# A change to a kernel

A Trainium2 kernel in raw Bass. Each change is traced through the code before it is run; then its result is given, and at the end why.

## The inputs

From the reference program:

~~~python
D_MODEL = 1024
BATCH = 1
SEQ = 512
DEPTH = 1
D_INNER = 2 * D_MODEL
D_ATTN = D_INNER // 2
D_SSM = D_INNER - D_ATTN
SB_HEAD_DIM = 64
SB_HEADS = D_ATTN // SB_HEAD_DIM
SSM_HEAD_DIM = 64
SSM_HEADS = D_SSM // SSM_HEAD_DIM
SSM_GROUPS = 2
SSM_STATE = 128
CONV_WIDTH = 4
SSD_CHUNK = 128
Q_BLOCK = 128
NORM_EPS = 1e-6
D_XBC = D_SSM + 2 * SSM_GROUPS * SSM_STATE
D_PROJ = 4 * D_ATTN + D_XBC + SSM_HEADS + D_SSM
DT_MIN = 1e-3
DT_MAX = 1e-1
DEPTH_2 = 2
ROPE_THETA = 500000.0
D_FF = 4 * D_MODEL
N_EVEN = (DEPTH_2 + 1) // 2
N_ODD = DEPTH_2 // 2
A_HEADS = 8
A_HEAD_DIM = 64
A_WIDTH = A_HEADS * A_HEAD_DIM
A_ROT_DIM = A_HEAD_DIM // 4
IDX_HEADS = 16
IDX_DIM = 64
TOPK_MAX = 256
B_GROUPS = 8
B_GROUP_DIM = 64
B_WIDTH = B_GROUPS * B_GROUP_DIM
CONV_WIDTH_2 = 3
EVEN_COLS = (A_WIDTH, A_WIDTH, A_WIDTH,
             IDX_HEADS * IDX_DIM, IDX_DIM, IDX_HEADS,
             B_WIDTH, B_WIDTH, B_WIDTH)
EVEN_IN_WIDTH = sum(EVEN_COLS)
EVEN_OUT_WIDTH = A_WIDTH + B_WIDTH
def setup_inputs(seed=0):
    out = dict(first_inputs(seed))
    for name, value in second_inputs(seed + 1).items():
        if name != "x":
            out[name + "_2"] = value
    return out
def setup_inputs(seed=0):
    import zlib
    import numpy as np
    out = dict(_drawn_inputs(seed))
    spreads = {}
    factors = {'conv_b': 4.149,
     'norm_mix_post_2': 3.173,
     'norm_ffn_pre_2': 3.345,
     'norm_ffn_post_2': 3.465,
     'odd_q_norm_2': 8.0,
     'odd_kv_norm_2': 4.819}
    for name, (base, spread) in spreads.items():
        noise = np.random.default_rng([zlib.crc32(name.encode()), seed]).standard_normal(out[name].shape)
        drawn = base * np.exp(spread * noise) if base else spread * noise
        out[name] = jnp.asarray(drawn.astype(out[name].dtype))
    for name, factor in factors.items():
        out[name] = (out[name] * factor).astype(out[name].dtype)
    return out
~~~

## The kernel

This version passes the check below. Parts that the changes do not touch are left out, as marked.

~~~python
import math
from contextlib import ExitStack
import concourse.bass as bass
from concourse import mybir
F32 = mybir.dt.float32
F32R = mybir.dt.float32r
I32 = mybir.dt.int32
ACT = mybir.ActivationFunctionType
ALU = mybir.AluOpType
AX = mybir.AxisListType.X
P = 128
SEQ = 512
DM = 1024
TT = SEQ // P
KT = DM // P
UNIT = 2048
NEG = -1e30
DROPPED = -3e38
CHOSEN = -2e38
EPS = 1e-6
H1 = 16
HD = 64
GROUPS = 2
HG = H1 // GROUPS
XBC_T = 12
A_H = 8
TOPK = 128
C_H = 16
C_QK = 96
C_NOPE = 64
Q_RANK = 384
KV_RANK = 256
THETA = 500000.0
N_PARAMS = 12
ROUNDER = 1.5 * 2.0 ** 23
TWO_PI = [6.28125, 1014 / 2.0 ** 19, 2 * math.pi - 6.28125 - 1014 / 2.0 ** 19]
PI_BELOW = 3.1415925
CLAMP = 20.0
IDX_AT = {1: 0, 2: 256, 3: 640}
def phase_table():
    def rounds(n):
        return [n] * 4, [n, n, n, 0]
# ... lines 43 to 59 left out
def transpose_table():
    rows = [("params", 2, 0), ("h", 8, 1), ("scan", 10, 0), ("y_attn", 8, 1), ("y_ssm", 8, 1), ("mix0", 8, 1),
            ("qi", 8, 0), ("ki", 1, 0), ("qk", 8, 0), ("attn", 4, 1), ("ffn0", 8, 1), ("mix1", 8, 1),
            ("cq", 3, 1), ("ckv", 2, 1), ("heads", 2 * C_H, 0), ("lat", 8, 1), ("ffn1", 8, 1)]
    n, split, table = 0, 0, {}
    for name, groups, is_split in rows:
        table[name] = (n, split)
        n += groups
        split += groups * is_split
    return table
def build_program(nc, x, c, w_ada, b_ada, norm_in_gain, w_in, conv_w, conv_b, dt_bias, a_log, d_skip,
# ... lines 71 to 74 left out
    PH = phase_table()
    TR = transpose_table()
    ctx = ExitStack()
    sems = {}
    def S(name):
        if name not in sems:
            sems[name] = ctx.enter_context(nc.semaphore(name))
        return sems[name]
    cursor = [(nc.sbuf_base + 63) // 64 * 64]
    place = {}
    def at(name, shape, dtype=F32, offset=None):
        size = 4
        for n in shape[1:]:
            size *= n
        if offset is None:
            offset = cursor[0]
            cursor[0] += (size + 31) // 32 * 32
        place[name] = offset
        return nc.alloc_sbuf_tensor_at(name, shape, dtype, offset=offset)
# ... lines 94 to 127 left out
    KB = 1024
    def arena(name, shape, kb, dtype=F32):
        return at(name, shape, dtype, offset=A0 + int(kb * KB))
# ... lines 131 to 206 left out
    PDT = ctx.enter_context(nc.psum_tensor("PDT", [P, 4, SEQ], F32))
    PM = ctx.enter_context(nc.psum_tensor("PM", [P, 4, SEQ], F32))
    PD = [PDT[:, b, :] for b in range(4)]
    PX = [PM, PDT]
# ... lines 211 to 213 left out
    ADA_SLOTS = [at(f"w_ada{n}", [P, UNIT], offset=o) for n, o in enumerate(ada_places)]
    ADA_COLUMNS = [DM, DM + 512, 0, 512, 2 * DM, 2 * DM + 512]
    C_C, C_CW, C_CB, C_SBG, C_SSG = 0, 8, 56, 68, 76
    C_QN, C_KN, C_CW2 = 0, 3, 5
    ROWS_A, ROWS_B = 84, 17
    SB_CHUNKS = [[(1, 0), (3, 384)], [(2, 0)], [(0, 0)]]
    SB_FIRST = [0, 512, 768]
    SB_WIDE = [512, 256, 512]
    SB_AT = {1: (0, 0), 3: (0, 384), 2: (1, 0), 0: (2, 0)}
    QB_AT = {3: (0, 0), 2: (1, 0), 0: (1, 384), 1: (2, 0)}
    QB_FIRST = {3: 0, 2: 512, 0: 896, 1: 1024}
    def kmajor(w):
        return w.rearrange("(k p) n -> p k n", p=P)
# ... lines 227 to 232 left out
    def wview(t, kn, n):
        return t[:, 0:kn * n].rearrange("p (k n) -> p k n", k=kn)
    def fl(ap):
        return ap.bitcast(F32)
    def loop(eng, n, body):
        if n == 1:
            body(0)
        else:
            with eng.Fori(0, n) as i:
                body(i)
    def dyn(t, i, b):
        return t[:, bass.ds(i * 4 + b, 1), :]
    def phase_done(eng, name):
        names = list(PH)
        after = PH[names[names.index(name) + 1]][1]
        for b in range(4):
            if after[b] > PH[name][1][b]:
                eng.wait_ge(S(f"bank_free{b}"), after[b])
    def full_wait(eng, name, b, r, unit):
        if b < 3:
            eng.wait_ge(S(f"bank_full{b}"), r + (PH[name][2][b] + 1))
        else:
            eng.wait_ge(S("w_used"), unit + 1)
    def pieces(name, rounds):
        return [(name, r, h, b) for r in range(rounds) for h in range(2) for b in range(4)]
    SB_PIECES = pieces("xbc", 3) + pieces("z_ssm", 2) + [("dt", 0, 0, 3)] + pieces("z_attn", 1)
    SCAN_PIECES = pieces("wout_a", 2)
    def k_tile(name, h):
        return 4 * (1 - h if name == "wo2" else h)
    INDEX_PIECES = pieces("qk2", 2)
    dt_head = SB_PIECES.index(("dt", 0, 0, 3)) // 3
    assert SB_PIECES.index(("dt", 0, 0, 3)) % 3 < 2
    def step_pieces(n):
        return SCAN_PIECES[(3 * n + 1) // 2:(3 * n + 4) // 2]
    NORM_ORDER = [("A", 0), ("A", 1), ("B", 0), ("A", 2), ("B", 1), ("A", 3), ("B", 2), ("C", 0), ("B", 3),
                  ("C", 1), ("C", 2), ("C", 3)]
    FIRST_ORDER = [("first", 0), ("first", 1), ("A", 0), ("first", 2), ("A", 1), ("B", 0), ("first", 3), ("A", 2),
                   ("B", 1), ("A", 3), ("B", 2), ("C", 0), ("B", 3), ("C", 1), ("C", 2), ("C", 3)]
    def rotation(view, heads, half, c, s, tmp):
        n = TT * heads * half
        shape = [P, TT, heads, half]
        cb = c[:, :, :].unsqueeze(2).to_broadcast(shape)
        sb = s[:, :, :].unsqueeze(2).to_broadcast(shape)
        x1, x2 = view[:, :, :, 0:half], view[:, :, :, half:2 * half]
        t = [tmp[:, j, 0:n].rearrange("p (a h d) -> p a h d", a=TT, h=heads) for j in range(4)]
        return [(t[0], x1, cb, ALU.mult), (t[1], x2, sb, ALU.mult), (t[2], x2, cb, ALU.mult),
                (t[3], x1, sb, ALU.mult), (x1, t[0], t[1], ALU.subtract), (x2, t[2], t[3], ALU.add)]
    block = ctx.enter_context(nc.Block())
    @block.sync
    def _(sp):
        def load(dst, src, sem="params"):
            sp.dma_start(dst, src).then_inc(S(sem), 16)
        def unit(u, par, kn, n, src):
            if not isinstance(u, int) or u >= 2:
                sp.wait_ge(S("w_split"), u - 1)
            sp.dma_start(wview(wraw[par], kn, n), src).then_inc(S(f"w_loaded{par}"), 16)
        def columns(name, w, n_chunks, c0, k0=0):
            u0 = PH[name][0]
            def body(i):
                cc = c0 + i * 512 if isinstance(i, int) else sp.snap(i * 512 + c0)
                for h in range(2):
                    par = (u0 + h) % 2
                    unit(i * 2 + (u0 + h), par, 4, 512,
                         w[:, k0 + 4 * h:k0 + 4 * h + 4, bass.ds(cc, 512)])
            loop(sp, n_chunks, body)
        def mlp(name, j):
            u0 = PH[name][0]
            def up(i, d):
                cc = i * 1024 + 512 * d if isinstance(i, int) else sp.snap(i * 1024 + 512 * d)
                return [w1_v[j][:, 4 * h:4 * h + 4, bass.ds(cc, 512)] for h in range(2)]
            def down(i, d):
                kk = i * 8 + 4 * d if isinstance(i, int) else sp.snap(i * 8 + 4 * d)
                return [w2_v[j][:, bass.ds(kk, 4), 512 * h:512 * h + 512] for h in range(2)]
            def four(i, first, srcs):
                for n, s in enumerate(srcs):
                    unit(i * 8 + (u0 + first + n), (u0 + first + n) % 2, 4, 512, s)
            four(0, 0, up(0, 0))
# ... lines 310 to 318 left out
        def ada(first, end):
            for n in range(first, end):
                cc = ADA_COLUMNS[n // 2]
                load(wview(ADA_SLOTS[n], 4, 512), w_ada_v[:, 4 * (n % 2):4 * (n % 2) + 4, cc:cc + 512],
                     f"ada_loaded{n}")
# ... lines 324 to 370 left out
        u0 = PH["gates"][0]
        for i, cc in enumerate((2640 + 512, 2640 + 1024, 2640)):
            for h in range(2):
                unit(u0 + 2 * i + h, (u0 + h) % 2, 4, 512, w_even_v[:, 4 * h:4 * h + 4, cc:cc + 512])
# ... lines 375 to 411 left out
    def _(pe):
        mm = nc.tensor.matmul
        def bank_wait(name, b, r):
            pe.wait_ge(S(f"bank_free{b}"), r + PH[name][1][b])
        def unit_wait(u):
            pe.wait_ge(S("w_split"), u + 1)
        def tm(bank, n, act, k0, ws, kn, nn, c0, start, stop, t):
            hi, lo = act
            wh, wl = wview(whi[ws], kn, nn), wview(wlo[ws], kn, nn)
            for k in range(kn):
                sth, stl = hi[:, k0 + k, t * P:t * P + P], lo[:, k0 + k, t * P:t * P + P]
                mm(bank, sth, wh[:, k, c0:c0 + n], start=start and k == 0, stop=False)
                mm(bank, sth, wl[:, k, c0:c0 + n], start=False, stop=False)
                last = mm(bank, stl, wh[:, k, c0:c0 + n], start=False, stop=stop and k == kn - 1)
            return last
        def fm(bank, act, k0, ws, f, start, stop):
            hi, lo = act
            wh, wl = wview(whi[ws], 4, 512), wview(wlo[ws], 4, 512)
            for k in range(4):
                sth, stl = wh[:, k, f * P:f * P + P], wl[:, k, f * P:f * P + P]
                mm(bank, sth, hi[:, k0 + k, :], start=start and k == 0, stop=False)
                mm(bank, sth, lo[:, k0 + k, :], start=False, stop=False)
                last = mm(bank, stl, hi[:, k0 + k, :], start=False, stop=stop and k == 3)
            return last
        def full(last, b):
            last.then_inc(S("w_used" if b == 3 else f"bank_full{b}"), 1)
# ... lines 438 to 453 left out
        def chunks(name, n, feature_major):
            loop(pe, n, lambda i: two_units(name, 0, i, i, 2, feature_major))
        def transposes(name, nk, src, first=0):
            for k in range(first, nk):
                n = TR[name][0] + k
                pe.wait_ge(S("tr_read"), max(TR[name][0], n - 3))
                for t in range(TT):
                    last = nc.tensor.transpose(PM[:, k % 4, t * P:t * P + P], src(t, k), ident[:, :])
                last.then_inc(S("tr_done"), 1)
        def tile_transposes(name, first=0, end=TT):
            for n in range(2 * first, 2 * end):
                t, q = n // 2, n % 2
                pe.wait_ge(S(f"{name}_made"), t + 1)
                pe.wait_ge(S("tr_read"), max(TR[name][0], TR[name][0] + n - 3))
                for k in range(4):
                    last = nc.tensor.transpose(PM[:, n % 4, k * P:k * P + P],
                                               xn[:, t, (4 * q + k) * P:(4 * q + k + 1) * P], ident[:, :])
                last.then_inc(S("tr_done"), 1)
# ... lines 472 to 482 left out
                    if h == 1:
                        full(last, b)
                    elif b < 2:
                        tile_transposes(tiles, b + 2, b + 3)
                if h == 0:
                    last.then_inc(S("w_used"), 1)
        def transposed(name, nk):
            pe.wait_ge(S("tr_read"), TR[name][0] + nk)
        def mlp(name, layer):
            u0 = PH[name][0]
            def up(first, r, i):
                two_units(name, first, r, i, 8, True)
            def down(par, first, r, i, m):
                pe.wait_ge(S("hidden_ready"), m * 4 + (32 * layer + 4))
                for h in range(2):
                    unit_wait(i * 8 + (u0 + first + h))
                    for b in range(4):
                        bank_wait(name, b, r + h)
                        full(tm(PD[b], 512, (mh_hi[par], mh_lo[par]), 0, (u0 + first + h) % 2, 4, 512,
                                0, True, True, b), b)
            up(0, 0, 0)
            with pe.Fori(0, 3) as i:
                up(2, i * 6 + 1, i)
                down(0, 4, i * 6 + 2, i, i * 2)
                up(6, i * 6 + 4, i)
                down(1, 8, i * 6 + 5, i, i * 2 + 1)
            up(2, 19, 3)
            down(0, 4, 20, 3, 6)
            down(1, 6, 22, 3, 7)
        pe.wait_ge(S("masks"), 1)
        pe.wait_ge(S("params_c"), 16)
        nc.tensor.transpose(PM[:, 3, 0:8], prm_a[0:8, :], ident[0:8, 0:8]).then_inc(S("tr_done"), 1)
        pe.wait_ge(S("c_ready"), 1)
        for n in range(12):
            j = n // 2
            pe.wait_ge(S(f"ada_loaded{n}"), 16)
            if n in (8, 10):
                bank_wait("ada_g", j - 4, 0)
            w = wview(ADA_SLOTS[n], 4, 512)
            for k in range(4):
                last = mm(PD[j % 4], silu_c[:, 4 * (n % 2) + k, :], w[:, k, :], start=n % 2 == 0 and k == 0,
                          stop=n % 2 == 1 and k == 3)
            last.then_inc(S("ada_used"), 1)
        pe.wait_ge(S("params"), 16 * N_PARAMS)
        nc.tensor.transpose(PM[:, 2, 0:ROWS_A], prm_a[0:ROWS_A, :], ident[0:ROWS_A, 0:ROWS_A])
        nc.tensor.transpose(PM[:, 2, P:P + ROWS_B], prm_b[0:ROWS_B, :], ident[0:ROWS_B, 0:ROWS_B]).then_inc(S("tr_done"), 1)
        pe.wait_ge(S("h_made"), TT)
        transposes("h", 8, lambda t, k: xn[:, t, k * P:k * P + P])
        transposed("h", 8)
        chunks("q", 2, True)
        chunks("k", 2, True)
        chunks("v", 2, False)
        def sb_scores(h):
            p0, ft = HD * (h % 2), h // 2
            for n, blocks in enumerate(SB_CHUNKS):
                if h:
                    pe.wait_ge(S("sb_weights"), 3 * (h - 1) + n + 1)
                for m, (s, c0) in enumerate(blocks):
                    w = SEQ - s * P
                    mm(PM[:, n, c0:c0 + w], kt[p0:p0 + HD, ft, s * P:s * P + P], qt[p0:p0 + HD, ft, s * P:SEQ],
                       start=m == 0, stop=False, skip_group_check=True)
                    last = mm(PM[:, n, c0:c0 + P], identr[:, :], mask_t[:, :], start=False, stop=False,
                              skip_group_check=True)
                last.then_inc(S("sb_z"), 1)
        def sb_tails(h):
            for n, blocks in enumerate(SB_CHUNKS):
                pe.wait_ge(S("sb_split"), 3 * h + max(n + 1, 2))
                for m, (s, c0) in enumerate(blocks):
                    for j in range(s, TT):
                        cj, cc = SB_AT[j]
                        a = SB_FIRST[cj] + cc
                        w = SEQ - j * P
                        st = neg_ge if j == s else neg_one
                        o = PM[:, n, c0 + (j - s) * P:c0 + (j - s) * P + w]
                        for part in (sb_hi, sb_lo):
                            last = mm(o, st[:, :], part[:, a:a + w], start=False,
                                      stop=m == len(blocks) - 1 and j == TT - 1 and part is sb_lo,
                                      skip_group_check=True)
                last.then_inc(S("sb_tail"), 1)
        def sb_values(h):
            if h >= 2:
                pe.wait_ge(S("sb_out"), h - 1)
            pe.wait_ge(S("sb_weights"), 3 * h + 3)
            for t in range(TT):
                for s in range(t + 1):
                    cj, cc = SB_AT[s]
                    a = SB_FIRST[cj] + cc + (t - s) * P
                    last = mm(PM[:, 3, (h % 2) * 256 + t * HD:(h % 2) * 256 + t * HD + HD], sb_w[:, a:a + P],
                              vo[:, s, h * HD:h * HD + HD], start=s == 0, stop=s == t)
            last.then_inc(S("sb_pv"), 1)
        for name in ("q", "k", "v"):
            phase_done(pe, name)
        def narrow(name, n):
            u = PH[name][0]
            unit_wait(u)
            bank_wait(name, 3, 0)
            wh, wl = wview(whi[u % 2], KT, n), wview(wlo[u % 2], KT, n)
            for k in range(KT):
                mm(PD[3][0:n, :], wh[:, k, :], hhi[:, k, :], start=k == 0, stop=False)
                mm(PD[3][0:n, :], wh[:, k, :], hlo[:, k, :], start=False, stop=False)
                last = mm(PD[3][0:n, :], wl[:, k, :], hhi[:, k, :], start=False, stop=k == KT - 1)
            last.then_inc(S("w_used"), 1)
        def turn_narrow(name, n, bank):
            pe.wait_ge(S("bank_free3"), PH[name][1][3] + 1)
            for t in range(TT):
                last = nc.tensor.transpose(bank[:, n * t:n * t + n], tall[0:n, t * P:t * P + P], ident[0:n, 0:n])
            last.then_inc(S(f"{name}_turned"), 1)
        def piece(name, r, h, b):
            u = PH[name][0] + 2 * r + h
            if name == "dt":
                narrow("dt", H1)
                return
            if b == 0:
                unit_wait(u)
            if h == 0:
                bank_wait(name, b, r)
            if name in ("xbc", "gates"):
                last = fm(PD[b], (hhi, hlo), 4 * h, u % 2, b, h == 0, h == 1)
            else:
                last = tm(PD[b], 512, (hhi, hlo), k_tile(name, h), u % 2, 4, 512, 0, h == 0, h == 1, b)
            if h == 1:
                full(last, b)
            elif b == 3:
                last.then_inc(S("w_used"), 1)
        for h in range(H1):
            sb_scores(h)
            if h:
                sb_values(h - 1)
            piece(*SB_PIECES[3 * h])
            piece(*SB_PIECES[3 * h + 1])
            sb_tails(h)
            piece(*SB_PIECES[3 * h + 2])
            if h == dt_head:
                turn_narrow("dt", H1, PD[3])
        sb_values(H1 - 1)
        for p in SB_PIECES[3 * H1:]:
            piece(*p)
        pe.wait_ge(S("conv_sum"), XBC_T)
        pe.wait_ge(S("sb_weights"), 3 * H1)
        pe.wait_ge(S("sb_out"), H1)
        gate_pieces = pieces("z_attn", 2)[8:]
        k0 = 0
        for p, k1 in zip(gate_pieces, (2, 4, 5, 7, 8, 9, 10)):
            piece(*p)
            if k1 == 9:
                pe.wait_ge(S("conv_done"), 2)
            transposes("scan", k1, lambda t, k: xbc[:, k, t * P:t * P + P], k0)
            k0 = k1
        transposed("scan", 10)
        pe.wait_ge(S("conv_done"), 4)
        pe.wait_ge(S("ld_made"), 1)
        mm(PM[:, 3, 0:64], tri_le[:, :], dts[:, 1, :], start=True, stop=True)
        mm(PM[:, 3, 64:128], tri_gt[:, :], dts[:, 1, :], start=True, stop=True)
        mm(PM[:, 3, 128:192], ones[:, :], dts[:, 1, :], start=True, stop=True).then_inc(S("scan_cum"), 1)
        for g in range(GROUPS):
            for t in range(TT):
                last = mm(PM[:, g, t * P:t * P + P], xbc[:, 8 + g, t * P:t * P + P], xbc[:, 10 + g, t * P:t * P + P],
                          start=True, stop=True)
        last.then_inc(S("scan_cb"), 1)
        piece(*gate_pieces[7])
        pe.wait_ge(S("cum_read"), 1)
        for half in range(2):
            pe.wait_ge(S("y_attn_made"), TT * (half + 1))
            transposes("y_attn", 4 * half + 4, lambda t, k: vo[:, t, k * P:k * P + P], 4 * half)
        transposed("y_attn", 8)
        def segment(n):
            t, g = n // 2, n % 2
            pe.wait_ge(S("ldm_made"), t + 1)
            if n:
                pe.wait_ge(S("scan_dec"), n)
            for h in range(HG):
                last = mm(PM[:, h // 4, (h % 4) * P:(h % 4) * P + P], ldm[:, g * HG + h, :], tri_le[:, :],
                          start=True, stop=True)
            last.then_inc(S("scan_seg"), 1)
        pe.wait_ge(S("scan_exps"), 1)
        segment(0)
        for n in range(2 * TT):
            t, g = n // 2, n % 2
            first, *rest = step_pieces(n)
            piece(*first)
            if t:
                pe.wait_ge(S("hst_made"), min(n, 2 * (TT - 1)))
                if n == 2 * TT - 1:
                    pe.wait_ge(S("off_read"), n - 2)
                mm(PM[:, 3, :], xbc[:, 10 + g, t * P:t * P + P], hst[:, g * 512:g * 512 + 512],
                   start=True, stop=True).then_inc(S("scan_off"), 1)
            for p in rest:
                piece(*p)
            pe.wait_ge(S("scan_m"), n + 1)
            if n:
# ... lines 673 to 687 left out
        for p in SCAN_PIECES[3 * TT:]:
            piece(*p)
        pe.wait_ge(S("y_ssm_made"), TT)
        transposes("y_ssm", 8, lambda t, k: yt[:, t, k * P:k * P + P])
# ... lines 692 to 703 left out
        for h in range(H1):
            p0 = HD * (h % 2)
            for t in range(1, TT):
                if h:
                    pe.wait_ge(S("idx_relu"), 3 * (h - 1) + t)
                mm(PM[:, t - 1, 0:(t + 1) * P], qit[p0:p0 + HD, h // 2, t * P:t * P + P],
                   kit[p0:p0 + HD, 0:(t + 1) * P], start=True, stop=True).then_inc(S("idx_dots"), 1)
            piece(*INDEX_PIECES[h])
        two_units("v2", 0, 0, 0, 2, False)
        chunks("gates", 2, True)
        for k, p in enumerate(pieces("gates", 3)[16:]):
            piece(*p)
            pe.wait_ge(S("qk_roped"), 1)
            transposes("qk", k + 1, lambda t, k: qk_tm[:, t, k * P:k * P + P], k)
        transposed("qk", 8)
        def logits(n, q, k, bias):
            X = PX[n % 2]
            for t in (3, 2, 0, 1):
                b, c0 = QB_AT[t]
                w = (t + 1) * P
                mm(X[:, b, c0:c0 + w], q(t), k(w), start=t != 0, stop=False, skip_group_check=True)
                bw = bias(t)
                last = mm(X[:, b, c0 + w - bw.shape[1]:c0 + w], identr[:, :], bw, start=False, stop=t != 2,
                          skip_group_check=True)
                if t != 2:
                    last.then_inc(S("att_logits"), 1)
        def probs_taken(n):
            pe.wait_ge(S("probs_s"), n)
            pe.wait_ge(S("probs_v"), n)
        def turn_probs(n, p):
            X = PX[n % 2]
            pe.wait_ge(S("att_exps"), 4 * n + 4)
            at_block = 0
            for t in (3, 2, 0, 1):
                for j in range(t + 1):
                    last = nc.tensor.transpose(X[:, at_block // 4, (at_block % 4) * P:(at_block % 4) * P + P],
                                               p[n % 2][:, QB_FIRST[t] + j * P:QB_FIRST[t] + j * P + P], ident[:, :])
                    at_block += 1
            last.then_inc(S("att_turned"), 1)
        def values(n, pt, v):
            c0 = 256 * (n % 2)
            probs_taken(n + 1)
            if n:
                pe.wait_ge(S("att_out"), n)
            for t in range(TT):
                for j in range(t + 1):
                    a = QB_FIRST[t] + j * P
                    last = mm(PM[:, 3, c0 + t * HD:c0 + t * HD + HD], pt[n % 2][:, a:a + P], v(j),
                              start=j == 0, stop=j == t)
            last.then_inc(S("att_pv"), 1)
# ... lines 754 to 767 left out
        wo2 = pieces("wo2", 1)
        piece(*wo2[0])
        pe.wait_ge(S("att_out"), A_H)
        for n in range(3):
            transposes("attn", n + 1 + n // 2, lambda t, k: v2[:, t, k * P:k * P + P], n)
            piece(*wo2[n + 1])
        transposed("attn", 4)
        for p in wo2[4:]:
            piece(*p)
        two_units("wo2", 2, 1, 0, 2, False)
        tile_transposes("ffn0")
# ... lines 779 to 806 left out
        def turn_qk(h, m):
            pe.wait_ge(S("tr_read"), TR["heads"][0] + 2 * h + m)
            for t in range(TT):
                src = k_tm[:, t, h, :] if m else q_tm[:, t, h * C_QK:h * C_QK + C_QK]
                last = nc.tensor.transpose(PDT[0:C_QK, 3, t * P:t * P + P], src, ident[:, :])
            last.then_inc(S("tr_done"), 1)
# ... lines 813 to 838 left out
    def _(act):
        def hi(i, base, stride):
            if isinstance(i, int):
                i, base = 0, i * stride + base
                if base >= PH["end"][0]:
                    return
            act.wait_ge(S(f"w_loaded{base % 2}"), i * (8 * stride) + 16 * (base // 2 + 1))
            if base >= 2:
                act.wait_ge(S("w_used"), i * stride + (base - 1))
            nc.scalar.activation(whi[base % 2][:, :], wraw[base % 2][:, :], ACT.Copy).then_inc(S("w_hi"), 1)
        def rounds(name, n, dst=None, func=ACT.Copy, scale=1.0, unrolled=False):
            u0 = PH[name][0]
            def body(i):
                hi(i, u0 + 1, 2)
                hi(i, u0 + 2, 2)
                for b in range(4):
                    if dst is not None:
                        full_wait(act, name, b, i, i * 2 + (u0 + 1))
                        nc.scalar.activation(dst(i, b), PD[b], func, scale=scale).then_inc(S(f"bank_free{b}"), 1)
# ... lines 858 to 862 left out
        def split_tiles(name, nk, gain, k0, after):
            act.wait_ge(S("w_used"), PH[after][0])
            for k in range(nk):
                act.wait_ge(S("tr_done"), TR[name][0] + k + 1)
                nc.scalar.activation(hhi[:, k0 + k, :], PM[:, k % 4, :], ACT.Copy, scale=gain(k))\
                    .then_inc(S("tr_hi"), 1)
        def copy_tiles(name, nk, dst, scale=lambda k: 1.0, func=ACT.Copy, first=0):
            for k in range(first, nk):
                act.wait_ge(S("tr_done"), TR[name][0] + k + 1)
                nc.scalar.activation(dst(k), PM[:, k % 4, :], func, scale=scale(k))\
                    .then_inc(S("tr_read"), 1)
        n_squares = [0]
        n_logs = [0]
        def square(src, total):
            n = n_squares[0]
            if n >= 2:
                act.wait_ge(S("squares"), n - 1)
            nc.scalar.activation(junk[:, n % 2, 0:src.shape[1]], src, ACT.Square, accum_out=total)\
                .then_inc(S("squares"), 1)
            n_squares[0] += 1
        def inverse_rms(s, t, src, d=DM, first_half=False):
            square(src, stat[:, s, t:t + 1])
            act.wait_ge(S("squares"), n_squares[0])
            nc.scalar.activation(stat[:, s, t:t + 1], stat[:, s, t:t + 1], ACT.Ln, scale=1.0 / d,
                                 bias=stat0[:, s, t:t + 1] if first_half else eps[:, :]).then_inc(S("logs"), 1)
            n_logs[0] += 1
            act.wait_ge(S("logs"), n_logs[0])
            nc.scalar.activation(rstd[:, s, t:t + 1], stat[:, s, t:t + 1], ACT.Exp, scale=-0.5)\
                .then_inc(S(f"rms{s}"), 1)
        def half_square(s, t, src):
            square(src, stat0[:, s, t:t + 1])
            act.wait_ge(S("squares"), n_squares[0])
            nc.scalar.activation(stat0[:, s, t:t + 1], stat0[:, s, t:t + 1], ACT.Identity, scale=1.0 / DM,
                                 bias=eps[:, :]).then_inc(S("logs"), 1)
            n_logs[0] += 1
        def norm_tiles(s, result, x_ready, name, after, early=None):
# ... lines 899 to 915 left out
        def output_layer(name, s, m):
            u0 = PH[name][0]
            hi(0, u0 + 2, 0)
            for b in range(4):
                full_wait(act, name, b, 0, u0 + 1)
                half_square(s, b, PD[b])
                nc.scalar.activation(m[:, b, 0:512], PD[b], ACT.Copy).then_inc(S(f"bank_free{b}"), 1)
            hi(0, u0 + 3, 0)
            hi(0, u0 + 4, 0)
        def second_half(name):
            def result(t):
                full_wait(act, name, t, 1, PH[name][0] + 3)
                return PD[t]
            return result
        def mlp(name, layer):
# ... lines 931 to 935 left out
                def relu(b):
                    full_wait(act, name, b, r, i * 8 + (u0 + first + 1))
                    if b >= 2:
                        act.wait_ge(S("hidden_ready"), base + (b - 1))
                    nc.scalar.activation(mh_r[:, b % 2, :], PD[b], ACT.Relu).then_inc(S(f"bank_free{b}"), 1)
                def part(b):
                    act.wait_ge(S("hidden_sq"), base + (b + 1))
                    nc.scalar.activation(mh_hi[MPAR[first]][:, b, :], mh_r[:, b % 2, :], ACT.Copy)\
                        .then_inc(S("hidden_hi"), 1)
# ... lines 945 to 954 left out
            def down(first, i):
                hi(i, u0 + first + 1, 8)
                hi(i, u0 + first + 2, 8)
            MPAR = {0: 0, 2: 1, 6: 0}
# ... lines 959 to 967 left out
        def mlp_sums(name, s):
            for h in range(2):
                def result(t):
                    act.wait_ge(S(f"bank_free{t}"), PH[name][1][t] + 23 + h)
                    return mixm[:, t, 512 * h:512 * h + 512]
                if h == 0:
                    for t in range(TT):
                        half_square(s, t, result(t))
            return result
# ... lines 977 to 990 left out
        def sb_head(h):
# ... lines 992 to 999 left out
            for n in range(3):
                a = slice(SB_FIRST[n], SB_FIRST[n] + SB_WIDE[n])
                act.wait_ge(S("sb_softplus"), 3 * h + n + 1)
                nc.scalar.activation(sb_hi[:, a], sb_l[:, a], ACT.Copy).then_inc(S("sb_high"), 1)
            after_piece(*SB_PIECES[3 * h])
            after_piece(*SB_PIECES[3 * h + 1])
            if h:
                act.wait_ge(S("sb_pv"), h)
            for n in range(3):
                a = slice(SB_FIRST[n], SB_FIRST[n] + SB_WIDE[n])
                act.wait_ge(S("sb_tail"), 3 * h + n + 1)
                nc.scalar.activation(sb_w[:, a], PM[:, n, 0:SB_WIDE[n]], ACT.Exp).then_inc(S("sb_weights"), 1)
            after_piece(*SB_PIECES[3 * h + 2])
        def after_piece(name, r, h, b):
            u = PH[name][0] + 2 * r + h
# ... lines 1015 to 1039 left out
        hi(0, u0 + 3, 0)
        act.wait_ge(S("sb_out"), H1)
        for t in range(TT):
            inverse_rms(1, t, vo[:, t, :])
# ... lines 1044 to 1047 left out
        def turned_scan(first, end):
            copy_tiles("scan", min(end, 8), lambda k: yt[:, :, k * P:k * P + P], func=ACT.Silu, first=first)
            copy_tiles("scan", end, lambda k: b_tm[:, :, (k - 8) * P:(k - 7) * P], first=max(first, 8))
        def scan_gate(t):
            nc.scalar.activation(zs[:, t, :], zs[:, t, :], ACT.Silu).then_inc(S("zs_silu"), 1)
# ... lines 1053 to 1098 left out
        def second_sum(t):
            act.wait_ge(S("x2_made"), TT + t + 1)
            return xres[:, t, 512:DM]
# ... lines 1102 to 1122 left out
        hi(0, PH["gates"][0] + 5, 0)
        for k, p in enumerate(pieces("gates", 3)[16:]):
            after_piece(*p)
            copy_tiles("qk", k + 1, lambda k: qkt[:, k, :], lambda k: HD ** -0.5 if k < 4 else 1.0, first=k)
        def convolution2_high(f):
            act.wait_ge(S("w_used"), PH["wo2"][0])
            act.wait_ge(S("conv2_out"), f + 1)
            nc.scalar.activation(hhi[:, 4 + f, :], ca[:, f, :], ACT.Copy).then_inc(S("conv2_hi"), 1)
        def exps(n, p, m, d):
            s = n % 2
            if n >= 2:
                act.wait_ge(S("att_turned"), n - 1)
            if n >= 4:
                act.wait_ge(S("att_out"), n - 3)
            for q, t in enumerate((3, 2, 0, 1)):
                b, c0 = QB_AT[t]
                w = (t + 1) * P
                act.wait_ge(S("att_max"), 4 * n + (1, 3, 3, 4)[q])
                nc.scalar.activation(p[s][:, QB_FIRST[t]:QB_FIRST[t] + w], PX[s][:, b, c0:c0 + w], ACT.Exp,
                                     bias=m[:, n % 4, t:t + 1], accum_out=d[:, n % 4, t:t + 1]).then_inc(S("att_exps"), 1)
        def turned(n, pt):
            act.wait_ge(S("att_turned"), n + 1)
            if n >= 2:
                act.wait_ge(S("att_pv"), n - 1)
            nc.scalar.activation(pt[n % 2][:, 0:SEQ], PX[n % 2][:, 0, :], ACT.Copy).then_inc(S("probs_s"), 1)
# ... lines 1148 to 1198 left out
        def turned_q(h):
            act.wait_ge(S("tr_done"), TR["heads"][0] + 2 * h + 1)
            nc.scalar.activation(qth[h % 2][0:C_QK, :], PDT[0:C_QK, 3, :], ACT.Copy, scale=C_QK ** -0.5)\
                .then_inc(S("tr_read"), 1)
# ... lines 1203 to 1222 left out
        def lo(i, base, stride):
            if base >= PH["end"][0]:
                return
            pool.wait_ge(S("w_hi"), i * stride + (base + 1))
            g.tensor_tensor(wlo[base % 2][:, :], wraw[base % 2][:, :], fl(whi[base % 2][:, :]), ALU.subtract)\
                .then_inc(S("w_split"), 1)
        def units(name, to):
            for u in range(PH[name][0] + 1, PH[to][0] + 1):
                lo(0, u, 0)
        def pairs(name, n):
            u0 = PH[name][0]
            def body(i):
                lo(i, u0 + 1, 2)
                lo(i, u0 + 2, 2)
            loop(pool, n, body)
# ... lines 1238 to 1287 left out
        def mlp(name, layer):
            u0 = PH[name][0]
            pool.wait_ge(S(f"post_mix{layer}"), TT)
            g.memset(mixm[:, :, :], 0.0).then_inc(S("acc_zero"), 1)
            for u in (1, 2):
                lo(0, u0 + u, 0)
            with pool.Fori(0, 3) as i:
                for u in range(3, 11):
                    lo(i, u0 + u, 8)
            for u in range(27, 33):
                lo(0, u0 + u, 0)
# ... lines 1299 to 1304 left out
    def _(dve):
        v = nc.vector
        chained = [0]
        def link(ins):
            chained[0] += 1
            ins.then_inc(S("dve_chain"), 1)
            dve.wait_ge(S("dve_chain"), chained[0])
        def split_tiles(name, nk, gain, k0):
            for k in range(nk):
                dve.wait_ge(S("tr_hi"), TR[name][1] + k + 1)
                v.scalar_tensor_tensor(out=hlo[:, k0 + k, :], in0=PM[:, k % 4, :], scalar=gain(k),
                                       in1=fl(hhi[:, k0 + k, :]), op0=ALU.mult, op1=ALU.subtract)\
                    .then_inc(S("tr_read"), 1)
# ... lines 1318 to 1337 left out
        def rope(view, heads, half, c, s, tmp, sem=None):
            for n, (out, a, b, op) in enumerate(rotation(view, heads, half, c, s, tmp)):
                ins = v.tensor_tensor(out, a, b, op)
                if n == 5 and sem is not None:
                    ins.then_inc(sem, 1)
                elif n in (3, 5):
                    link(ins)
        for j, c0 in enumerate((DM, DM + 512, 0, 512)):
            dve.wait_ge(S("ada_used"), 2 * j + 2)
            if j == 0:
                dve.wait_ge(S("rows_mod"), 32)
            v.tensor_tensor(mod[:, c0:c0 + 512], PD[j], b_row[:, c0:c0 + 512], ALU.add).then_inc(S(f"bank_free{j}"), 1)
            if j == 3:
                dve.wait_ge(S("bank_free3"), 1)
            if j < 2:
                dve.wait_ge(S(f"bank_free{j}"), 1)
                link(v.scalar_tensor_tensor(out=mod[:, c0:c0 + 512], in0=mod[:, c0:c0 + 512], scalar=1.0,
                                            in1=row_a[:, c0 - DM:c0 - DM + 512], op0=ALU.add, op1=ALU.mult))
            if j == 1:
                for t in range(TT):
# ... lines 1358 to 1365 left out
        for j in range(2):
            dve.wait_ge(S("ada_used"), 8 + 2 * j + 2)
            v.tensor_tensor(gate[:, 512 * j:512 * j + 512], PD[j], row_b[:, 512 * j:512 * j + 512], ALU.add)\
                .then_inc(S(f"bank_free{j}"), 1)
        dve.wait_ge(S("tr_done"), 2)
        v.tensor_copy(col_a[:, 0:ROWS_A], PM[:, 2, 0:ROWS_A]).then_inc(S("tr_read"), 1)
        v.tensor_copy(col_b[:, 0:ROWS_B], PM[:, 2, P:P + ROWS_B]).then_inc(S("tr_read"), 1)
        split_tiles("h", 8, lambda k: 1.0, 0)
        dve.wait_ge(S("freqs"), 16)
        link(v.tensor_copy(pos_f[:, :], pos_i[:, :]))
        link(v.tensor_tensor(ang[:, :, :], pos_f[:, :].unsqueeze(2).to_broadcast([P, TT, 24]),
                             freq[:, :].unsqueeze(1).to_broadcast([P, TT, 24]), ALU.mult))
        link(v.tensor_scalar(ang_n[:, :, :], ang[:, :, :], 1.0 / (2 * math.pi), ROUNDER, ALU.mult, ALU.add))
        link(v.tensor_scalar(ang_n[:, :, :], ang_n[:, :, :], -ROUNDER, None, ALU.add))
        for part in TWO_PI:
            link(v.scalar_tensor_tensor(out=ang[:, :, :], in0=ang_n[:, :, :], scalar=-part, in1=ang[:, :, :],
                                        op0=ALU.mult, op1=ALU.add))
        v.tensor_scalar(ang[:, :, :], ang[:, :, :], PI_BELOW, -PI_BELOW, ALU.min, ALU.max).then_inc(S("angles"), 1)
        dve.wait_ge(S("sines"), 2)
        link(v.tensor_tensor(ang_s[:, :, :], ang_s[:, :, :], ang_s[:, :, :], ALU.mult))
        v.tensor_scalar(cosq[:, :, :], ang_s[:, :, 0:8], -2.0, 1.0, ALU.mult, ALU.add)
        v.tensor_scalar(cosm[:, :, :], ang_s[:, :, 8:24], -2.0, 1.0, ALU.mult, ALU.add)
        v.tensor_copy(sinq[:, :, :], sinall[:, :, 0:8])
        link(v.tensor_copy(sinm[:, :, :], sinall[:, :, 8:24]))
        def sb_emit(h):
            dve.wait_ge(S("sb_pv"), h + 1)
            v.tensor_copy(vo[:, :, h * HD:h * HD + HD],
                          PM[:, 3, (h % 2) * 256:(h % 2) * 256 + 256].rearrange("p (t d) -> p t d", t=TT))\
                .then_inc(S("sb_out"), 1)
        rows4 = [P, TT, H1]
        def narrow_out(name, n):
            dve.wait_ge(S("w_used"), PH[name][0] + 1)
            v.tensor_copy(tall[0:n, :], PD[3][0:n, :]).then_inc(S("bank_free3"), 1)
        def dt_raw():
            dve.wait_ge(S("dt_turned"), 1)
            v.tensor_tensor(dts[:, 5, :].rearrange("p (t h) -> p t h", t=TT),
                            PD[3][:, 0:64].rearrange("p (t h) -> p t h", t=TT),
                            small[:, 0:16].unsqueeze(1).to_broadcast(rows4), ALU.add).then_inc(S("bank_free3"), 1)
            dve.wait_ge(S("bank_free3"), PH["z_attn"][1][3])
            v.tensor_scalar(dts[:, 0, :], dts[:, 5, :], CLAMP, None, ALU.min).then_inc(S("dt_clamped"), 1)
        def convolution(ct):
            acc = conv_acc[:, ct % 2, :]
            dve.wait_ge(S(f"bank_free{ct % 4}"), PH["xbc"][1][ct % 4] + ct // 4 + 1)
            if ct == 0:
                dve.wait_ge(S("pads"), 1)
            if ct >= 2:
                dve.wait_ge(S("conv_sum"), ct - 1)
            col = [col_a[:, C_CW + 12 * j + ct:C_CW + 12 * j + ct + 1] for j in range(4)]
            link(v.tensor_scalar(acc, xbc[:, ct, 0:SEQ], col[0], col_a[:, C_CB + ct:C_CB + ct + 1], ALU.mult, ALU.add))
            for j in range(1, 3):
                link(v.scalar_tensor_tensor(out=acc, in0=xbc[:, ct, j:j + SEQ], scalar=col[j], in1=acc,
                                            op0=ALU.mult, op1=ALU.add))
            v.scalar_tensor_tensor(out=xbc[:, ct, 0:SEQ], in0=xbc[:, ct, 3:3 + SEQ], scalar=col[3], in1=acc,
                                   op0=ALU.mult, op1=ALU.add).then_inc(S("conv_sum"), 1)
        for h in range(H1):
            for n in range(3):
                a = slice(SB_FIRST[n], SB_FIRST[n] + SB_WIDE[n])
                dve.wait_ge(S("sb_z"), 3 * h + n + 1)
                if h:
                    dve.wait_ge(S("sb_split"), 3 * (h - 1) + n + 1)
                v.tensor_scalar(sb_l[:, a], PM[:, n, 0:SB_WIDE[n]], CLAMP, None, ALU.min).then_inc(S("sb_clamped"), 1)
            if h:
                sb_emit(h - 1)
            if h == dt_head + 1:
                dt_raw()
            for n in range(3):
                a = slice(SB_FIRST[n], SB_FIRST[n] + SB_WIDE[n])
                dve.wait_ge(S("sb_ln"), 3 * h + n + 1)
                v.tensor_tensor(sb_l[:, a], PM[:, n, 0:SB_WIDE[n]], sb_l[:, a], ALU.max).then_inc(S("sb_softplus"), 1)
            for n in range(3):
                a = slice(SB_FIRST[n], SB_FIRST[n] + SB_WIDE[n])
                dve.wait_ge(S("sb_high"), 3 * h + n + 1)
                v.tensor_tensor(sb_lo[:, a], sb_l[:, a], fl(sb_hi[:, a]), ALU.subtract).then_inc(S("sb_split"), 1)
            if h == dt_head:
                narrow_out("dt", H1)
            if 3 <= h < 3 + XBC_T:
                convolution(h - 3)
        sb_emit(H1 - 1)
        for b in range(TT):
            full_wait(dve, "z_attn", b, 0, PH["z_attn"][0] + 1)
            v.tensor_copy(za[:, b, 0:512], PD[b]).then_inc(S(f"bank_free{b}"), 1)
        dve.wait_ge(S("dt_ln"), 1)
        link(v.tensor_tensor(dts[:, 0, :], dts[:, 5, :], dts[:, 0, :], ALU.max))
        v.scalar_tensor_tensor(out=dts[:, 1, :].rearrange("p (t h) -> p t h", t=TT),
                               in0=dts[:, 0, :].rearrange("p (t h) -> p t h", t=TT), scalar=-1.0,
                               in1=small[:, 16:32].unsqueeze(1).to_broadcast(rows4), op0=ALU.mult, op1=ALU.mult)\
            .then_inc(S("ld_made"), 1)
        dve.wait_ge(S("rms1"), TT)
        def gated_attention(half):
            for t in range(TT):
                if half:
                    dve.wait_ge(S(f"bank_free{t}"), PH["z_attn"][1][t] + 2)
                else:
                    dve.wait_ge(S("za_silu"), t + 1)
                cols = slice(512 * half, 512 * half + 512)
                v.scalar_tensor_tensor(out=vo[:, t, cols], in0=vo[:, t, cols], scalar=rstd[:, 1, t:t + 1],
                                       in1=za[:, t, cols], op0=ALU.mult, op1=ALU.mult).then_inc(S("y_attn_made"), 1)
        gated_attention(0)
        dve.wait_ge(S("scan_cb"), 1)
        for g in range(GROUPS):
            op = v.tensor_tensor(cbm[:, 4 * g:4 * g + 4, :], PM[:, g, :].rearrange("p (t l) -> p t l", t=TT),
                                 tri_le[:, :].unsqueeze(1).to_broadcast([P, TT, P]), ALU.mult)
        op.then_inc(S("cbm_made"), 1)
        dve.wait_ge(S("scan_cum"), 1)
        v.tensor_copy(dts[:, 2:5, :], PM[:, 3, 0:192].rearrange("p (a b) -> p a b", a=3)).then_inc(S("cum_read"), 1)
        def log_decays(t):
            v.tensor_tensor(ldm[:, :, :], tri_gt[:, :].unsqueeze(1).to_broadcast([P, H1, P]),
                            dts[:, 1, t * H1:t * H1 + H1].unsqueeze(2).to_broadcast([P, H1, P]), ALU.mult)\
                .then_inc(S("ldm_made"), 1)
        log_decays(0)
        gated_attention(1)
        def per_head(row, t, g, n=HG):
            a = t * H1 + g * HG
            return dts[:, row, a:a + n].unsqueeze(2).to_broadcast([P, n, HD])
        def heads(ap):
            return ap.rearrange("p (h d) -> p h d", d=HD)
        split_tiles("y_attn", 8, lambda k: col_a[:, C_SBG + k:C_SBG + k + 1], 0)
        dve.wait_ge(S("cbm_made"), 1)
        dve.wait_ge(S("scan_exps"), 1)
        dve.wait_ge(S("zs_silu"), TT)
        for t in range(TT):
            if t:
                dve.wait_ge(S("scan_diag"), 2 * t)
                dve.wait_ge(S("xdte_made"), t)
            link(v.tensor_tensor(heads(xdt[:, :]), heads(yt[:, t, :]), per_head(0, t, 0, H1), ALU.mult))
            if t < TT - 1:
                if t:
                    dve.wait_ge(S("scan_st"), 2 * t)
                v.tensor_tensor(heads(xdte[:, :]), heads(xdt[:, :]), per_head(3, t, 0, H1), ALU.mult)\
                    .then_inc(S("xdte_made"), 1)
            for g in range(GROUPS):
                n = 2 * t + g
                cols = slice(g * 512, g * 512 + 512)
                dve.wait_ge(S("scan_dec"), n + 1)
                v.tensor_tensor(dec[g][:, :, :], dec[g][:, :, :],
# ... lines 1501 to 1532 left out
        def add_mix(b, i):
            full_wait(dve, "wout_s", b, i, PH["wout_s"][0] + 2 * i + 1)
            cols = slice(512 * i, 512 * i + 512)
            m = mix[:, b, cols]
            v.tensor_tensor(m, PD[b], m, ALU.add).then_inc(S(f"bank_free{b}"), 1)
            dve.wait_ge(S(f"bank_free{b}"), PH["wout_s"][1][b] + i + 1)
            link(v.tensor_tensor(m, m, gate[:, cols], ALU.mult))
            v.tensor_tensor(xres[:, b, cols], xres[:, b, cols], m, ALU.add).then_inc(S("x2_made"), 1)
        for b in range(4):
            add_mix(b, 0)
        def last_norm(t):
            v.scalar_tensor_tensor(out=xres[:, t, :], in0=xres[:, t, :], scalar=rstd[:, 3, t:t + 1], in1=row_a[:, :],
                                   op0=ALU.mult, op1=ALU.mult).then_inc(S("first_out"), 1)
        dve.wait_ge(S("row_f"), 16)
        norm_tiles(3, FIRST_ORDER, lambda t: add_mix(t, 1), last_norm, "mix0", 16)
        def post_norm(s, m, row, sem, psum=None):
            def step(t):
# ... lines 1550 to 1552 left out
                else:
                    dve.wait_ge(S(f"bank_free{t}"), PH[psum][1][t] + 1)
                    for h, src in enumerate((m[:, t, 0:512], PD[t])):
                        op = v.scalar_tensor_tensor(out=m[:, t, 512 * h:512 * h + 512], in0=src,
                                                    scalar=rstd[:, s, t:t + 1], in1=row[:, 512 * h:512 * h + 512],
# ... lines 1558 to 1616 left out
        def convolution2_low(f):
            dve.wait_ge(S("conv2_hi"), f + 1)
            v.tensor_tensor(hlo[:, 4 + f, :], ca[:, f, :], fl(hhi[:, 4 + f, :]), ALU.subtract)\
                .then_inc(S("conv2_done"), 1)
        def row_max(n, m):
            for q, t in enumerate((3, 2, 0, 1)):
                b, c0 = QB_AT[t]
                dve.wait_ge(S("att_logits"), 3 * n + [1, 2, 2, 3][q])
                v.reduce_max(m[:, n % 4, t:t + 1], PX[n % 2][:, b, c0:c0 + (t + 1) * P], AX, negate=True)\
                    .then_inc(S("att_max"), 1)
        def turned(n, pt):
            dve.wait_ge(S("att_turned"), n + 1)
            if n >= 2:
                dve.wait_ge(S("att_pv"), n - 1)
            v.tensor_copy(pt[n % 2][:, SEQ:1280], PX[n % 2][:, 1:3, :].rearrange("p a b -> p (a b)")[:, 0:1280 - SEQ])\
                .then_inc(S("probs_v"), 1)
        def emit(n, d, dst):
            s = n % 2
            dve.wait_ge(S("att_exps"), 4 * n + 4)
            link(v.reciprocal(d[:, n % 4, :], d[:, n % 4, :]))
            dve.wait_ge(S("att_pv"), n + 1)
            v.tensor_tensor(dst, PM[:, 3, 256 * s:256 * s + 256].rearrange("p (t d) -> p t d", t=TT),
                            d[:, n % 4, :].unsqueeze(2).to_broadcast([P, TT, HD]), ALU.mult).then_inc(S("att_out"), 1)
# ... lines 1640 to 1654 left out
        def mlp(name, layer):
            u0 = PH[name][0]
            MPAR = {0: 0, 2: 1, 6: 0}
            def up(first, i, m):
                base = m * 4 + 32 * layer
                def square(b, r):
                    dve.wait_ge(S(f"bank_free{b}"), r + (PH[name][1][b] + 1))
                    v.tensor_tensor(mh_r[:, b % 2, :], mh_r[:, b % 2, :], mh_r[:, b % 2, :], ALU.mult)\
                        .then_inc(S("hidden_sq"), 1)
                def low(b):
                    dve.wait_ge(S("hidden_hi"), base + (b + 1))
                    v.tensor_tensor(mh_lo[MPAR[first]][:, b, :], mh_r[:, b % 2, :], fl(mh_hi[MPAR[first]][:, b, :]),
                                    ALU.subtract).then_inc(S("hidden_ready"), 1)
# ... lines 1668 to 1676 left out
            def down(first, r, i):
                for h in range(2):
                    for b in range(4):
                        full_wait(dve, name, b, r + h, i * 8 + (u0 + first + h))
                        m = mixm[:, b, 512 * h:512 * h + 512]
                        v.tensor_tensor(m, PD[b], m, ALU.add).then_inc(S(f"bank_free{b}"), 1)
# ... lines 1683 to 1693 left out
        def last_sum(name, h, b):
            full_wait(dve, name, b, 22 + h, PH[name][0] + 30 + h)
            m = mixm[:, b, 512 * h:512 * h + 512]
            v.tensor_tensor(m, PD[b], m, ALU.add).then_inc(S(f"bank_free{b}"), 1)
# ... lines 1698 to 1715 left out
        def turned_k(h):
            dve.wait_ge(S("tr_done"), TR["heads"][0] + 2 * h + 2)
            v.tensor_copy(kth[h % 2][0:C_QK, :], PDT[0:C_QK, 3, :]).then_inc(S("tr_read"), 1)
# ... lines 1719 to 1742 left out
NAMES = ["x", "c", "w_ada", "b_ada", "norm_in_gain", "w_in", "conv_w", "conv_b", "dt_bias", "a_log", "d_skip",
# ... lines 1744 to 1747 left out
def kernel(**inputs):
# ... lines 1749 to 1753 left out
    for name in NAMES:
        a = np.ascontiguousarray(inputs[name])
        arrays[f"in_{name}"] = a
        args.append(nc.dram_tensor(f"in_{name}", a.shape, mybir.dt.from_np(a.dtype), kind="ExternalInput").ap())
    args.append(nc.dram_tensor("out_0", (1, SEQ, DM), F32, kind="ExternalOutput").ap())
# ... lines 1759 to 1762 left out
~~~

## The check

Each version is built for the chip and then run in the instruction-level simulator with its race detector on. The run must end, and the outputs must be finite and agree with the reference within bounds. A version can fail by a data race, a semaphore race, a deadlock, NaN or inf, wrong values, a read of memory that it has not written, or a refusal by the build. The simulator fills memory that was never written with NaN and refuses most reads of bytes that still belong to an earlier tile.

## Change 1, to the kernel above

~~~diff
--- before.py
+++ after.py
@@ -541,6 +541,8 @@
                     w = SEQ - s * P
                     mm(PM[:, n, c0:c0 + w], kt[p0:p0 + HD, ft, s * P:s * P + P], qt[p0:p0 + HD, ft, s * P:SEQ],
                        start=m == 0, stop=False, skip_group_check=True)
+            for n, blocks in enumerate(SB_CHUNKS):
+                for s, c0 in blocks:
                     last = mm(PM[:, n, c0:c0 + P], identr[:, :], mask_t[:, :], start=False, stop=False,
                               skip_group_check=True)
                 last.then_inc(S("sb_z"), 1)
@@ -606,9 +608,9 @@
                 last.then_inc(S("w_used"), 1)
         for h in range(H1):
             sb_scores(h)
+            piece(*SB_PIECES[3 * h])
             if h:
                 sb_values(h - 1)
-            piece(*SB_PIECES[3 * h])
             piece(*SB_PIECES[3 * h + 1])
             sb_tails(h)
             piece(*SB_PIECES[3 * h + 2])
@@ -1424,8 +1426,6 @@
                 if h:
                     dve.wait_ge(S("sb_split"), 3 * (h - 1) + n + 1)
                 v.tensor_scalar(sb_l[:, a], PM[:, n, 0:SB_WIDE[n]], CLAMP, None, ALU.min).then_inc(S("sb_clamped"), 1)
-            if h:
-                sb_emit(h - 1)
             if h == dt_head + 1:
                 dt_raw()
             for n in range(3):
@@ -1436,6 +1436,8 @@
                 a = slice(SB_FIRST[n], SB_FIRST[n] + SB_WIDE[n])
                 dve.wait_ge(S("sb_high"), 3 * h + n + 1)
                 v.tensor_tensor(sb_lo[:, a], sb_l[:, a], fl(sb_hi[:, a]), ALU.subtract).then_inc(S("sb_split"), 1)
+            if h:
+                sb_emit(h - 1)
             if h == dt_head:
                 narrow_out("dt", H1)
             if 3 <= h < 3 + XBC_T:
~~~

### Trace

1. The diff, hunk by hunk.
   - PE `sb_scores(h)`: the score matmuls for all three chunks (PM banks 0, 1, 2) come first. A second loop then adds `mask_t` and increments `sb_z` per chunk.
   - PE head loop: `piece(*SB_PIECES[3 * h])` (PDT bank b) moves ahead of `sb_values(h - 1)` (PM bank 3).
   - DVE: `sb_emit(h - 1)` leaves its place after the clamps.
   - DVE: it returns after the `sb_split` loop. It reads PM bank 3, writes `vo` and increments `sb_out`.

2. Does the new matmul order change accumulation? Chunk 0 has blocks (1,0), w=384, and (3,384), w=128. The first has `start=m == 0` and clears bank 0. The second finds columns 384:512 clear and overwrites. The masks then add at 0:128 and 384:512. Chunks 1 and 2 have one block each. The Trainium skill's PSUM page states that a matmul without the first flag adds where the bit is set and overwrites where it is clear. Each column gets start, score and mask in the same order as before, so the values hold.

3. Are the `sb_z` counts right? `last.then_inc(S("sb_z"), 1)` stays inside `for n`, giving three per head. For h=0 the counts are 1, 2, 3, for h=7 they reach 24, and for h=15 they reach 48, matching `3 * h + n + 1`. DVE clamps bank 0 only after its mask, while PE is in banks 1 and 2.

4. Can the scores block? Scores(h) now need `sb_weights` 3h before any `sb_z` of head h. ACT makes those after `sb_tail` 3h and `sb_pv` h-1, from tails(h-1) and values(h-2), both already issued by PE. No cycle arises from the printed lines.

5. Can piece 3h wait on values(h-1)? For h=1 this is piece 3, and for h=4 it is piece 12 (r=1, h=1, b=0). A first-half piece needs its bank evacuated from piece 3h-4, which belongs to an earlier head. ACT reaches `after_piece(*SB_PIECES[3 * h])` before waiting `sb_pv` h. The body of `after_piece` is left out, so its placement of `hi` is not settled; the printed lines show no cycle.

6. Can the moved emit hang? In iteration h it waits `sb_pv` >= h, raised by values(h-1), which PE issues before tails(h). Of the emits, values(h-1) needs only those through h-3, by `sb_out` >= h-2; its `sb_weights` 3h come from tails(h-1), already issued. At h=15 that is 13, from emit(12) in iteration 13. `dt_raw` in iteration 14 stands ahead of the emit and waits for `dt_turned`, which PE raises at the end of its iteration 13, once `narrow_out` in iteration 13 has raised `bank_free3`. No cycle.

7. Is bank 3 still ordered for the same half? values(2) writes columns 0:256 after `sb_out` >= 1, so emit(0) has finished reading them. values(15) waits for 14, covering emit(13). That half is closed by `pe.wait_ge(S("sb_out"), h - 1)`.

8. What about the other half of the same bank? values(1) writes columns 256:512 of bank 3 while emit(0) reads 0:256. values(1) takes no `sb_out` wait, since `if h >= 2`. Before the change the chain was emit(0), then DVE `sb_split` 4..6, then tails(1), ACT `sb_weights` 4..6, then values(1). The DVE queue is strict FIFO, so emit(0) was ordered by that chain.
   Now `sb_split` reaches 6 before emit(0) is issued. PE can run tails(1), ACT can raise `sb_weights` to 6, and PE can go through scores(2) and piece 6 to values(1), with none of them requiring emit(0).

9. Does another wait restore the order? `sb_scores(2)` waits only on `sb_weights` 4..6. Piece 6 (r=0, h=1, b=2) takes no bank or unit wait. The clamps of head 2 follow emit(0) on DVE, but their first PE effect comes at tails(2), after values(1). A middle case is the same: values(7) needs `sb_out` 6, leaving emit(6) free, because `sb_split` 24 precedes it. For values(13), `turn_narrow` waits for `bank_free3` from `narrow_out`, which follows emit(12). That covers one head only. values(15) needs 14, leaving emit(14) open.

10. Does disjointness of columns save it? The Trainium skill's PSUM page says that a TensorE write and a VectorE read in one bank and quadrant collide even at disjoint columns, and asks for semaphore guarding by bank. Both accesses span all 128 partitions. In time, emit(0) would usually finish while chunk 2's tails and exponential run, but that is duration and not an order.

11. Does `vo` race? emit(0) writes columns 0:64 and values(1) reads 64:128 of each row, so the bytes are disjoint. That closes.

12. The arithmetic survives and no hang is visible. The fault met first is the unordered bank 3 pair, emit(0) against values(1), repeated at most later heads. The forecast is a race report on a PSUM bank; the remaining doubt is that usual timing keeps the two apart.

Verdict before the run: it fails with a data race (chance of passing: 20 in 100).

### Result

The version failed with a data race.

~~~text
PsumBankConflict: PSUM bank conflict (core 0): PE WRITE(PM) and the earlier DVE READ(PM) both use PSUM bank 7, partitions 0-31, and nothing orders them: the earlier instruction is DVE instruction #58 and engine PE is only synchronized with DVE instructions through #57.
Prior Instruction I-11260 : DVE TensorCopy wait:S[sb_pv]>=1 out=[dt.float32@vo_101_set:[[4096, 128], [1024, 4], [1, 64]]] in=[dt.float32@PM_set+1536:[[2048, 128], [1, 256]]]  update:S[sb_out]++1
Current Instruction I-1387 :  PE Matmult wait:S[sb_weights]>=6 out=[dt.float32@PM_set+1792:[[2048, 128], [1, 64]]] in=[dt.float32@vo_101_set+64:[[4096, 128], [1, 64]], dt.float32@sb_w_105_set+768:[[1280, 128], [1, 128]]] start_tensor_calc=True stop_tensor_calc=True tile_size=(128, 128) tile_position=(0, 0) 
~~~

## Trying a fix

Step 8 found this. The DVE TensorCopy at `PM_set+1536` is `emit(0)`, the PE Matmult at `PM_set+1792` is `values(1)`, and `sb_weights` 6 no longer implies DVE instruction #58. `sb_values(h)` must itself wait for `emit(h - 1)`, which keeps the later emit.

~~~diff
--- before.py
+++ after.py
@@ -563,6 +563,6 @@
                 last.then_inc(S("sb_tail"), 1)
         def sb_values(h):
-            if h >= 2:
-                pe.wait_ge(S("sb_out"), h - 1)
+            if h:
+                pe.wait_ge(S("sb_out"), h)
             pe.wait_ge(S("sb_weights"), 3 * h + 3)
             for t in range(TT):
~~~

`values(h)` now starts after emits 0 to h - 1, so every read of bank 3 is closed, including `emit(14)` before `values(15)`. The new risk is a deadlock: `emit(h - 1)` sits in DVE iteration h and needs `sb_pv` h from `values(h - 1)`, which PE issued an iteration earlier. From PE its `sb_split` work needs only scores already issued and, through ACT, earlier work such as tails(h - 1). The increment of `emit(h)` follows `values(h)`, so the new count is not raced. Left-out ACT lines leave a small doubt. Chance of passing: 93 in 100.

The patched version passed the check.

The run confirms that waiting for `sb_out` h cures the bank 3 race without a deadlock; the patched version was not run on a chip. The patch rules out the overlap of `values(h)` with `emit(h - 1)`, which is the fault itself, and keeps all of change 1, whose hunks were not tested alone. The forecast's "needs only scores already issued" is too narrow: in iteration 14 `dt_raw`, ahead of the emit, also waits for `dt_turned`.

## Why change 1 failed

The deciding rule is in the Trainium skill's PSUM page: PSUM is guarded by bank and quadrant, disjoint columns included. Before the change the emit stood ahead of the `sb_split` increments on DVE, so the chain from split through tail to weights ordered every emit through `emit(h - 1)` before `values(h)`. The one-head-late `sb_out` wait named only the emits through `emit(h - 2)`, the reuse of the same half, and the chain covered those too. By the same page, an actual overlap on a chip raises `PSUM_COLLISION` and can corrupt the read.

The trace in hindsight. The forecast was right, by the real cause. Steps 8 and 10 decided it, and both hold. The result settles step 9's doubt for the reported pair: no other wait orders it. Step 5 left the body of `after_piece` open; the patched version keeps the piece order and ran to its end, so that order does not hang. Step 5's "piece 3h-4" is false at h=14: the `dt` piece stands between, so the earlier user of bank 1 before piece 42 is piece 37. It still belongs to an earlier head, so the step's conclusion stands. Step 12's doubt about usual timing does not matter to the checker, which asks for an order. The failing run stopped at heads 0 and 1, so it did not reach the later heads named in step 9; the new wait covers them too.

To carry over. When a PSUM read is moved later on its queue, check whether the increments it now follows were what ordered it before another engine's next write to that bank. A wait sized for reuse of one half of the bank does not guard the other half.
